# A change to a kernel

A Trainium2 kernel in Tile. Each change is traced through the code before it is run; then its result is given, and at the end why.

## The inputs

From the reference program:

~~~python
D_MODEL = 1024
BATCH = 1
SEQ = 128
DEPTH = 4
DEC_BATCH = 1
DEC_SEQ = 256
PAST_LEN = 128
GRID_W = 64
N_MIXERS = 3
N_MLA = (DEPTH + 2) // 3
N_HGRN = (DEPTH + 1) // 3
N_SWA = DEPTH // 3
MLA_HEADS = 8
MLA_Q_LORA = 512
MLA_KV_LORA = 256
MLA_NOPE_DIM = 128
MLA_ROPE_DIM = 64
MLA_V_DIM = 128
MLA_SCALE = (MLA_NOPE_DIM + MLA_ROPE_DIM) ** -0.5
HG_HEADS = 8
HG_DK = D_MODEL // HG_HEADS
HG_DV = D_MODEL // HG_HEADS
HG_CHUNK = 32
SWA_HEADS = 16
SWA_KV_HEADS = 4
SWA_GROUP = SWA_HEADS // SWA_KV_HEADS
SWA_HEAD_DIM = 64
SWA_WINDOW = 128
SWA_BLOCK = 128
SWA_SCALE = SWA_HEAD_DIM ** -0.5
D_FF = -(-8 * D_MODEL // (3 * 256)) * 256
Q_BLOCK = 128
ROPE_BASE = 10000.0
NORM_EPS = 1e-6
NEG_INF = -1e30
kernel_name = 'hybrid_dit_mla_hgrn2_swa_step'
F32 = jnp.float32
~~~

The reference program's inputs, by name, type and shape:

~~~text
x_prompt: float32 [1, 128, 1024]
x_sample: float32 [1, 256, 1024]
cache_mla_ckv: float32 [1, 2, 128, 256]
cache_mla_krope: float32 [1, 2, 128, 64]
state_hgrn: float32 [1, 1, 2, 8, 128, 128]
cache_swa_k: float32 [1, 1, 128, 4, 64]
cache_swa_v: float32 [1, 1, 128, 4, 64]
c: float32 [1, 1024]
c_ctx: float32 [1024]
ada_w: float32 [4, 1024, 6144]
ada_b: float32 [4, 6144]
norm_mix: float32 [4, 1024]
norm_ffn: float32 [4, 1024]
ffn_w_gate: float32 [4, 1024, 2816]
ffn_w_up: float32 [4, 1024, 2816]
ffn_w_down: float32 [4, 2816, 1024]
final_norm: float32 [1024]
mla_w_dq: float32 [2, 1024, 512]
mla_q_norm: float32 [2, 512]
mla_w_uq: float32 [2, 512, 1536]
mla_w_dkv: float32 [2, 1024, 320]
mla_kv_norm: float32 [2, 256]
mla_w_uk: float32 [2, 256, 1024]
mla_w_uv: float32 [2, 256, 1024]
mla_w_o: float32 [2, 1024, 1024]
hg_w_q: float32 [1, 1024, 1024]
hg_w_f: float32 [1, 2, 1024, 1024]
hg_w_i: float32 [1, 1024, 1024]
hg_w_g: float32 [1, 1024, 1024]
hg_o_norm: float32 [1, 128]
hg_w_o: float32 [1, 1024, 1024]
hg_lb_logits: float32 [2, 4, 1024]
swa_w_q: float32 [1, 1024, 1024]
swa_w_k: float32 [1, 1024, 256]
swa_w_v: float32 [1, 1024, 256]
swa_w_o: float32 [1, 1024, 1024]
swa_sink: float32 [1, 16]
~~~

## The kernel

This version passes the check below. Parts that the changes do not touch are left out, as marked.

~~~python
from contextlib import ExitStack, nullcontext
import ml_dtypes
import numpy as np
import concourse.bacc as _bacc
import concourse.bass as bass
import concourse.tile as tile
from concourse import mybir
from concourse.bass_utils import run_bass_kernel_spmd
F32 = mybir.dt.float32
F32R = mybir.dt.float32r
BF16 = mybir.dt.bfloat16
I32 = mybir.dt.int32
AF = mybir.ActivationFunctionType
ALU = mybir.AluOpType
AX = mybir.AxisListType
PSUM = bass.MemoryType.PSUM
P = 128
D = 1024
KD = 8
T = 384
TB = 386
NC = 128
DEPTH = 4
NFF = 22
EPS = 1e-6
GRID_W = 64
MLA_SCALE = 192 ** -0.5
SWA_SCALE = 64 ** -0.5
GROUPS = ((0, 0, NC), (1, NC, T))
SWAP16 = list(range(16, 32)) + list(range(16))
FEED = 0.5
WB = 3
RB = 4
AB = 3
LAG = 2
C_GAIN = 0
C_QN = 72
C_KVN = 80
C_ON = 84
C_SINK = 85
C_LB = 101
C_ADAB = 165
C_CC = 357
C_N = 373
def build(nc, tc, ia, oa, layers=range(DEPTH)):
    with ExitStack() as top:
        _build(nc, tc, ia, oa, layers, top)
def _build(nc, tc, ia, oa, layers, top):
    V, S, G, TE, SP = nc.vector, nc.scalar, nc.gpsimd, nc.tensor, nc.sync
    const = top.enter_context(tc.tile_pool(name="const", bufs=1))
    wp = top.enter_context(tc.tile_pool(name="wp", bufs=1))
    hp = top.enter_context(tc.tile_pool(name="hp", bufs=1))
    tp = top.enter_context(tc.tile_pool(name="tp", bufs=2))
    pacc = top.enter_context(tc.tile_pool(name="pacc", bufs=2, space=PSUM))
    patt = top.enter_context(tc.tile_pool(name="patt", bufs=3, space=PSUM))
    pmis = top.enter_context(tc.tile_pool(name="pmis", bufs=1, space=PSUM))
    def acc():
        return pacc.tile([P, 512], F32, tag="acc", name="acc")
    def scp():
        return patt.tile([P, 512], F32, tag="sc", name="scps")
    def ttp():
        return patt.tile([P, 512], F32, tag="tt", name="ttps", bufs=2)
    def misp():
        return pmis.tile([P, 512], F32, tag="mis", name="misps")
    rot = [0]
    def acc6():
        rot[0] += 1
        return (acc, scp)[rot[0] % 2]()
    cst = const.tile([P, C_N], F32, name="cst")
    SP.dma_start(out=cst, in_=ia["cst"])
    xT = const.tile([P, KD, T], F32, name="xT")
    idsel = const.tile([P, 134], F32, name="idsel")
    ident, sel4, sel2 = idsel[:, 0:128], idsel[:, 128:132], idsel[:, 132:134]
    gains = cst[:, C_GAIN:C_QN].rearrange("p (a k) -> p a k", k=8)
    epst = const.tile([P, 1], F32, name="epst")
    V.memset(epst, EPS)
    ones = {}
    for n in (1024, 512, 256, 128):
        ones[n] = const.tile([P, P], F32, name=f"ones{n}")
        G.memset(ones[n], 1.0 / n)
    cond = const.tile([P, 8, 32], F32, name="cond")
    V.memset(cond, 0.0)
    last_silu = [S.activation(out=cond[:, :, 0:2], in_=cst[:, C_CC:C_CC + 16].rearrange("p (k v) -> p k v", v=2),
                              func=AF.Silu)]
    cbc = const.tile([P, 2, 1024], F32, name="cbc")
    def ln_exp():
        with tc.issue_after(last_silu[0].ins):
            S.preload_act_table_set("natural_log_exp_and_others")
# ... lines 89 to 93 left out
    def wsplit(src, cols, keep=False):
        raw = wp.tile([P, 1024], F32, tag="raw", name="raw", bufs=RB)
        d = SP.dma_start(out=raw[:, :cols], in_=src)
        hi = wp.tile([P, 1024], F32R, tag="whi", name="whi", bufs=WB)
        lo = wp.tile([P, 1024], F32R, tag="wlo", name="wlo", bufs=WB)
        a = S.activation(out=hi[:, :cols], in_=raw[:, :cols], func=AF.Copy)
        b = V.tensor_tensor(out=lo[:, :cols], in0=raw[:, :cols], in1=hi[:, :cols].bitcast(F32), op=ALU.subtract)
        ada_tick(d.ins, a.ins, b.ins)
        return (hi, lo, raw) if keep else (hi, lo)
    def mm3(out, ah, al, bh, bl, start, stop):
        TE.matmul(out, lhsT=ah, rhs=bh, start=start, stop=False)
        TE.matmul(out, lhsT=ah, rhs=bl, start=False, stop=False)
        TE.matmul(out, lhsT=al, rhs=bh, start=False, stop=stop)
    def gemm(ps, w, n, xh, xl, k0=0, off=0, start=True, stop=True):
        hi, lo = w
        for k in range(n):
            c = slice(off + k * 128, off + (k + 1) * 128)
            mm3(ps, hi[:, c], lo[:, c], xh[:, k0 + k], xl[:, k0 + k],
                start and k == 0, stop and k == n - 1)
    def rstd_of(sumsq, n, r):
# ... lines 114 to 116 left out
        y = tp.tile([P, T], F32, tag="rsy", name="rsy", bufs=1)
        t = tp.tile([P, T], F32, tag="rst", name="rst", bufs=1)
        S.activation(out=r, in_=ps, func=AF.Ln, bias=epst)
        S.activation(out=y, in_=r, func=AF.Exp, scale=-0.5)
        V.tensor_tensor(out=t, in0=y, in1=y, op=ALU.mult)
        V.scalar_tensor_tensor(out=t, in0=ps, scalar=EPS, in1=t, op0=ALU.add, op1=ALU.mult)
        V.tensor_scalar(out=t, in0=t, scalar1=-0.5, scalar2=1.5, op0=ALU.mult, op1=ALU.add)
        V.tensor_tensor(out=r, in0=y, in1=t, op=ALU.mult)
        return r
    class SumSq:
        def __init__(self, tag, count, split=False):
            self.t = tp.tile([P, T], F32, tag="ss" + tag, name="ss" + tag, bufs=1)
            self.n = 0
            self.count = count
            self.split = split
            self.parts = [self.t]
        def add(self, src, bias=None):
            q = self.t if self.n == 0 else tp.tile([P, T], F32, tag="sq", name="sq")
            if bias is None:
                S.activation(out=q, in_=src, func=AF.Square)
            else:
                for v, c0, c1 in GROUPS:
                    S.activation(out=q[:, c0:c1], in_=src[:, c0:c1], func=AF.Square, bias=bias[:, v:v + 1])
            self.n += 1
            if self.n == self.count and self.split:
                self.parts.append(q)
            elif self.n > 1:
                V.tensor_tensor(out=self.t, in0=self.t, in1=q, op=ALU.add)
    mods = {}
    def mod_of(L):
        if L not in mods:
            mods[L] = const.tile([P, 6, 8, 2], F32, tag="mod", name="mod", bufs=2)
        return mods[L]
    def ada_pe(L, seg, tag, bufs, x_at=()):
        mod = mod_of(L)
        ps = ttp()
        for k in range(8):
# ... lines 154 to 156 left out
            raw = wp.tile([P, 1024], F32, tag=tag, name="araw", bufs=bufs)
# ... lines 158 to 162 left out
        sb = wp.tile([P, 1024], F32, tag=tag, name="adasb", bufs=bufs)[:, 0:512]
        S.activation(out=sb, in_=ps, func=AF.Copy)
# ... lines 165 to 169 left out
        bias = cst[:, b0:b0 + 8].rearrange("p (c j) -> p c j", j=4).unsqueeze(3).to_broadcast([P, 2, 4, 2])
        V.tensor_tensor(out=mod[:, seg].rearrange("p (c j) v -> p c j v", j=4), in0=src, in1=bias, op=ALU.add)
    def ada_pair(L, g, tag, bufs):
        mod = mod_of(L)
        ps = ttp()
        for k in range(8):
            for hf in range(2):
                raw = wp.tile([P, 1024], F32, tag=tag, name="araw", bufs=bufs)
# ... lines 178 to 184 left out
        sb = wp.tile([P, 1024], F32, tag=tag, name="adasb", bufs=bufs)[:, 0:512]
        S.activation(out=sb, in_=ps, func=AF.Copy)
# ... lines 187 to 190 left out
        dst = mod[:, 2 * g:2 * g + 2].rearrange("p s (c j) v -> p (s c) j v", j=4)
        b0 = C_ADAB + L * 48 + g * 16
        bias = cst[:, b0:b0 + 16].rearrange("p (c j) -> p c j", j=4).unsqueeze(3).to_broadcast([P, 4, 4, 2])
        V.tensor_tensor(out=dst, in0=src, in1=bias, op=ALU.add)
    prods, sums = [], []
    def ada_start(d):
        L, seg, k = feed.pop(0)
        raw = wp.tile([P, 1024], F32, tag="araw", name="araw", bufs=AB)
        with tc.issue_after(d) if d else nullcontext():
            SP.dma_start(out=raw, in_=ia["adaT"][L, seg * 8 + k])
        pr = wp.tile([P, 1024], F32, tag="apr", name="apr", bufs=1)
        G.tensor_tensor(out=pr, in0=raw, in1=cbc[:, 0], op=ALU.mult)
        G.tensor_tensor(out=raw, in0=raw, in1=cbc[:, 1], op=ALU.mult)
        prods.append([LAG, L, seg, k, (pr, raw)])
    def ada_sum(a):
        _, L, seg, k, pr = prods.pop(0)
        with tc.issue_after(a) if a else nullcontext():
            for v in range(2):
                S.activation(out=pr[v], in_=pr[v], func=AF.Copy, accum_out=mod_of(L)[:, seg, k, v:v + 1])
        if k == 7:
            sums.append([1, L, seg])
    def ada_bias(b):
        _, L, seg = sums.pop(0)
        b0 = C_ADAB + L * 48 + seg * 8
        mod = mods[L]
        with tc.issue_after(b) if b else nullcontext():
            V.tensor_tensor(out=mod[:, seg], in0=mod[:, seg],
                            in1=cst[:, b0:b0 + 8].unsqueeze(2).to_broadcast([P, 8, 2]), op=ALU.add)
    def ada_tick(d, a, b):
        while sums and sums[0][0] <= 0:
            ada_bias(b)
        while prods and prods[0][0] <= 0:
            ada_sum(a)
        for q in prods + sums:
            q[0] -= 1
        credit[0] += credit[1]
        while credit[0] >= 1.0 and feed:
            credit[0] -= 1.0
            ada_start(d)
    def ada_jobs(L, segs):
        feed.extend((L, seg, k) for seg in segs for k in range(8))
    def need(L, *segs):
        def late(q, o):
            return any(x[o] == L and x[o + 1] in segs for x in q)
        while late(feed, 0):
            ada_start(None)
        while late(prods, 1):
            ada_sum(None)
        while late(sums, 1):
            ada_bias(None)
    class Norm:
        def __init__(self, L, which):
            need(L, 3 * which + 1)
            self.L, self.which = L, which
            mod = mods[L]
            self.A = tp.tile([P, 8, 2], F32, tag="modA", name="modA")
            gi = L if which == 0 else 4 + L
            V.scalar_tensor_tensor(out=self.A, in0=mod[:, 3 * which + 1], scalar=1.0,
                                   in1=gains[:, gi].unsqueeze(2).to_broadcast([P, 8, 2]),
                                   op0=ALU.add, op1=ALU.mult)
            self.hh = hp.tile([P, KD, TB], F32R, tag="hh", name="hh")
            self.hl = hp.tile([P, KD, TB], F32R, tag="hl", name="hl")
            self.ss = SumSq("x", KD)
        def shift(self):
            need(self.L, 3 * self.which)
            B = mods[self.L][:, 3 * self.which]
            S.activation(out=self.hh[:, :, T:TB], in_=B, func=AF.Copy)
            V.tensor_tensor(out=self.hl[:, :, T:TB], in0=B, in1=self.hh[:, :, T:TB].bitcast(F32), op=ALU.subtract)
        def chunk(self, k):
            self.ss.add(xT[:, k])
            for v, c0, c1 in GROUPS:
                a = self.A[:, k, v:v + 1]
                S.activation(out=self.hh[:, k, c0:c1], in_=xT[:, k, c0:c1], func=AF.Copy, scale=a)
                V.scalar_tensor_tensor(out=self.hl[:, k, c0:c1], in0=xT[:, k, c0:c1], scalar=a,
                                       in1=self.hh[:, k, c0:c1].bitcast(F32), op0=ALU.mult, op1=ALU.subtract)
        def done(self):
            self.r = rstd_of(self.ss.parts, 1024, tp.tile([P, T], F32, tag="rh", name="rh", bufs=1))
        def proj(self, src, pool):
            if early:
                return early.pop(0)
            w = wsplit(src, 1024)
            ps = pool()
            gemm(ps[:, :TB], w, 8, self.hh, self.hl)
            b = tp.tile([P, 2], F32, tag="hb", name="hb", bufs=8)
            V.tensor_copy(out=b, in_=ps[:, T:TB])
            return self.scaled(ps), b
        def scaled(self, ps):
            t = tp.tile([P, T], F32, tag="ev", name="ev", bufs=3)
            V.tensor_tensor(out=t, in0=ps[:, :T], in1=self.r, op=ALU.mult)
            return t
    class Final:
        def __init__(self):
            self.ss = SumSq("x", KD, True)
        def shift(self):
            pass
        def chunk(self, k):
            self.ss.add(xT[:, k])
            S.activation(out=xT[:, k], in_=xT[:, k], func=AF.Copy, scale=gains[:, 8, k:k + 1])
        def done(self):
            self.r = rstd_of(self.ss.parts, 1024, tp.tile([P, T], F32, tag="rh", name="rh", bufs=1))
    def residual(L, which, m, ps, nxt):
        for v, c0, c1 in GROUPS:
            V.scalar_tensor_tensor(out=xT[:, m, c0:c1], in0=ps[:, c0:c1],
                                   scalar=mods[L][:, 3 * which + 2, m, v:v + 1],
                                   in1=xT[:, m, c0:c1], op0=ALU.mult, op1=ALU.add)
        nxt.chunk(m)
    def proj_out(L, src, oh, ol):
        while extra:
            extra.pop(0)()
        need(L, 2)
        nxt = Norm(L, 1)
        nxt.shift()
        for m in range(8):
            w = wsplit(src[m], 1024)
            ps = acc()
            gemm(ps[:, :T], w, 8, oh, ol)
            residual(L, 0, m, ps, nxt)
        nxt.done()
        return nxt
    def addb(eng, out, t, b, rows=slice(0, P), cols=(0, T)):
        for v, c0, c1 in GROUPS:
            c0, c1 = max(c0, cols[0]), min(c1, cols[1])
            if c0 >= c1:
                continue
            o = out[:, c0 - cols[0]:c1 - cols[0]]
            if eng is S:
                S.activation(out=o, in_=t[rows, c0:c1], func=AF.Identity, bias=b[rows, v:v + 1])
            else:
                eng.tensor_scalar(out=o, in0=t[rows, c0:c1], scalar1=b[rows, v:v + 1], scalar2=None, op0=ALU.add)
    def ohl():
        return (hp.tile([P, KD, T], F32R, tag="bh", name="oh"), hp.tile([P, KD, T], F32R, tag="bl", name="ol"))
    def to_tokens(dst, t, pool):
        ps = pool()
        for i in range(3):
            TE.transpose(ps[:, i * 128:(i + 1) * 128], t[:, i * 128:(i + 1) * 128], ident)
        S.activation(out=dst, in_=ps[:, :T].rearrange("p (t c) -> p t c", t=3), func=AF.Copy)
    def load_tab(pool):
        tab = pool.tile([P, 2, 256], F32, name="tab")
        SP.dma_start(out=tab, in_=ia["tab"][:, 0:512].rearrange("p (a t) -> p a t", a=2))
        return tab
    def rope(tab, dst, z, tmp_pool):
        sh = tmp_pool.tile([P, 256], F32, tag="rsh", name="rsh", bufs=1)
        V.stream_shuffle(out=sh, in_=z, mask=SWAP16)
        t1 = tmp_pool.tile([P, 256], F32, tag="rt1", name="rt1", bufs=1)
        G.tensor_tensor(out=t1, in0=z, in1=tab[:, 0], op=ALU.mult)
        V.tensor_tensor(out=sh, in0=sh, in1=tab[:, 1], op=ALU.mult)
        for d, rows in dst:
            V.tensor_tensor(out=d, in0=t1[rows], in1=sh[rows], op=ALU.add)
    def softmax_pt(pool, psA, psB, scale, sink, ptb):
        m3 = pool.tile([P, 3], F32, tag="m3", name="m3")
        V.tensor_reduce(out=m3[:, 0:1], in_=psA[:, 0:128], axis=AX.X, op=ALU.max)
        V.tensor_reduce(out=m3[:, 1:2], in_=psA[:, 128:512], axis=AX.X, op=ALU.max)
        V.tensor_reduce(out=m3[:, 2:3], in_=psB[:, 0:384], axis=AX.X, op=ALU.max)
        nm = pool.tile([P, 3], F32, tag="nm", name="nm")
        if sink is None:
            V.tensor_scalar(out=nm, in0=m3, scalar1=-scale, scalar2=None, op0=ALU.mult)
        else:
            V.tensor_scalar(out=nm, in0=m3, scalar1=-scale, scalar2=sink[1], op0=ALU.mult, op1=ALU.min)
        pr = pool.tile([P, 896], F32, tag="pr", name="pr")
        s3 = pool.tile([P, 3], F32, tag="s3", name="s3")
        for i, (src, c0, c1) in enumerate(((psA[:, 0:128], 0, 128), (psA[:, 128:512], 128, 512),
                                           (psB[:, 0:384], 512, 896))):
            S.activation(out=pr[:, c0:c1], in_=src, func=AF.Exp, scale=scale, bias=nm[:, i:i + 1],
                         accum_out=s3[:, i:i + 1])
        if sink is not None:
            es = pool.tile([P, 3], F32, tag="es", name="es")
            S.activation(out=es, in_=nm, func=AF.Exp, bias=sink[0])
            V.tensor_tensor(out=s3, in0=s3, in1=es, op=ALU.add)
        r3 = pool.tile([P, 3], F32, tag="r3", name="r3")
        V.reciprocal(out=r3, in_=s3)
        for i, (c0, c1) in enumerate(((0, 128), (128, 512), (512, 896))):
            V.tensor_scalar(out=pr[:, c0:c1], in0=pr[:, c0:c1], scalar1=r3[:, i:i + 1], scalar2=None,
                            op0=ALU.mult)
        pt = pool.tile([P, 896], F32, tag="pt", name="pt", bufs=ptb)
        order = [0, 1, 4, 2, 5, 3, 6]
        t1 = ttp()
        for i, b in enumerate(order[:4]):
            TE.transpose(t1[:, i * 128:(i + 1) * 128], pr[:, b * 128:(b + 1) * 128], ident)
        S.activation(out=pt[:, 0:512], in_=t1, func=AF.Copy)
        t2 = ttp()
        for i, b in enumerate(order[4:]):
            TE.transpose(t2[:, i * 128:(i + 1) * 128], pr[:, b * 128:(b + 1) * 128], ident)
        V.tensor_copy(out=pt[:, 512:896], in_=t2[:, 0:384])
        return pt
    def pv(out, v, c0, c1, pt, **kw):
        TE.matmul(out[:, 0:128], lhsT=v[:, 0, c0:c1], rhs=pt[:, 0:128], start=True, stop=True, **kw)
        for j in range(3):
            TE.matmul(out[:, 128:384], lhsT=v[:, 1 + j, c0:c1], rhs=pt[:, 128 + 256 * j:384 + 256 * j],
                      start=j == 0, stop=j == 2, **kw)
    def mla(L, j, H):
        with ExitStack() as es:
            p1 = es.enter_context(tc.tile_pool(name="mla1", bufs=1))
            p2 = es.enter_context(tc.tile_pool(name="mla2", bufs=2))
            tab = load_tab(p1)
            ckv = p1.tile([P, 2, 512], F32, name="ckv")
            SP.dma_start(out=ckv[:, :, 384:512], in_=ia["cckv"][j])
            kr = [p1.tile([P, 512], F32, name=f"kr{e}") for e in range(2)]
# ... lines 388 to 391 left out
            for b in range(2):
                t, hb = H.proj(ia["dkv"][j, b], acc6)
                kss.add(t, hb)
                c = C_KVN + 2 * j + b
                for v, c0, c1 in GROUPS:
                    V.tensor_scalar(out=ckv[:, b, c0:c1], in0=t[:, c0:c1], scalar1=hb[:, v:v + 1],
                                    scalar2=cst[:, c:c + 1], op0=ALU.add, op1=ALU.mult)
            rk = rstd_of(kss.parts, 256, p1.tile([P, T], F32, tag="rq", name="rk"))
            ch = p1.tile([P, 2, 512], F32R, name="ch")
            cl = p1.tile([P, 2, 512], F32R, name="cl")
# ... lines 402 to 405 left out
            SP.dma_start(out=oa["o_ckv"][j], in_=ckv[:, :, 0:NC])
            t, hb = H.proj(ia["dkv"][j, 2], acc6)
            for e in range(2):
                rows = slice(64 * e, 64 * e + 64)
                addb(S, kr[e][rows], t, hb, rows, (0, NC))
            z = p2.tile([P, 256], F32, tag="z", name="z")
            addb(S, z, t, hb, cols=(NC, T))
            rope(tab, [(kr[e][64 * e:64 * e + 64, NC:T], slice(64 * e, 64 * e + 64)) for e in range(2)], z, p2)
            SP.dma_start(out=oa["o_krope"][j], in_=kr[0][0:64, 0:NC])
            qss = SumSq("m", 4)
            qh = p1.tile([P, 4, T], F32R, name="qh")
            ql = p1.tile([P, 4, T], F32R, name="ql")
            for b in range(4):
                t, hb = H.proj(ia["dq"][j, b], acc6)
                qss.add(t, hb)
                c = C_QN + 4 * j + b
                for v, c0, c1 in GROUPS:
                    V.tensor_scalar(out=t[:, c0:c1], in0=t[:, c0:c1], scalar1=hb[:, v:v + 1],
                                    scalar2=cst[:, c:c + 1], op0=ALU.add, op1=ALU.mult)
                S.activation(out=qh[:, b], in_=t, func=AF.Copy)
                V.tensor_tensor(out=ql[:, b], in0=t, in1=qh[:, b].bitcast(F32), op=ALU.subtract)
            rq = rstd_of(qss.parts, 512, p1.tile([P, T], F32, tag="rq", name="rq"))
            oh, ol = ohl()
            vh = [hp.tile([P, 4, 512], F32, tag=n, name="v") for n in ("hh", "hl")]
            uqw = {}
            for hpair in range(4):
                if extra:
                    extra.pop(0)()
                if hpair % 2 == 0:
                    hf = hpair // 2
                    wh, wl = wsplit(ia["uv"][j, hf], 1024)
                    for t in range(4):
                        ps = acc()
                        for k in range(2):
                            c = slice(k * 512, (k + 1) * 512)
# ... lines 441 to 447 left out
                for b in range(3):
                    gb = 3 * hpair + b
                    if gb % 2 == 0:
                        uqw = wsplit(ia["uq"][j, gb // 2], 1024)
                    ps = acc()
                    gemm(ps[:, :T], uqw, 4, qh, ql, off=(gb % 2) * 512)
                    qt = p2.tile([P, T], F32, tag="qn", name="qn", bufs=5)
                    if b < 2:
                        V.tensor_tensor(out=qt, in0=ps[:, :T], in1=rq, op=ALU.mult)
                    else:
                        V.tensor_tensor(out=qt[:, :NC], in0=ps[:, :NC], in1=rq[:, :NC], op=ALU.mult)
                        z = p2.tile([P, 256], F32, tag="z", name="z")
                        V.tensor_tensor(out=z, in0=ps[:, NC:T], in1=rq[:, NC:T], op=ALU.mult)
                        rope(tab, [(qt[:, NC:T], slice(0, P))], z, p2)
                    qn.append(qt)
                for e in range(2):
                    h = 2 * hpair + e
                    ps = acc()
                    off = (h % 4) * 256
                    gemm(ps, ukw, 2, ch, cl, off=off)
                    kn = p2.tile([P, 512], F32, tag="kn", name="kn")
                    S.activation(out=kn, in_=ps, func=AF.Copy)
                    psA, psB = scp(), scp()
                    for out, qs, ks in ((psA[:, 0:128], 0, slice(0, 128)), (psA[:, 128:512], 1, slice(128, 512)),
# ... lines 472 to 474 left out
                        TE.matmul(out, lhsT=qn[2][:, qc], rhs=kr[e][:, ks], start=False, stop=True)
                    pt = softmax_pt(p2, psA, psB, MLA_SCALE, None, 1)
                    po = misp()
                    pv(po, vh[h // 4], h % 4 * 128, (h % 4 + 1) * 128, pt)
# ... lines 479 to 481 left out
    def swa(L, H):
        with ExitStack() as es:
            p1 = es.enter_context(tc.tile_pool(name="swa1", bufs=1))
            p2 = es.enter_context(tc.tile_pool(name="swa2", bufs=2))
            tab = load_tab(p1)
            bm = p1.tile([P, 384], BF16, name="bm")
            SP.dma_start(out=bm, in_=ia["bm"])
            nsink = p1.tile([P, 16], F32, name="nsink")
            V.tensor_scalar(out=nsink, in0=cst[:, C_SINK:C_SINK + 16], scalar1=-1.0, scalar2=None, op0=ALU.mult)
            kz = [[p1.tile([P, 512], F32, name=f"kz{b}{e}") for e in range(2)] for b in range(2)]
            v = p1.tile([P, 4, 256], F32, name="sv")
            SP.dma_start(out=v[:, 3], in_=ia["cv"])
            for b in range(2):
                t, hb = H.proj(ia["sk"][b], acc6)
                for e in range(2):
                    rows = slice(64 * e, 64 * e + 64)
                    V.memset(kz[b][e][64 * (1 - e):64 * (1 - e) + 64, :], 0.0)
                    SP.dma_start(out=kz[b][e][rows, 384:512], in_=ia["ck"][b, rows])
                    addb(S, kz[b][e][rows], t, hb, rows, (0, NC))
                z = p2.tile([P, 256], F32, tag="z", name="z")
                addb(S, z, t, hb, cols=(NC, T))
                rope(tab, [(kz[b][e][64 * e:64 * e + 64, NC:T], slice(64 * e, 64 * e + 64)) for e in range(2)], z, p2)
                for e in range(2):
                    rows = slice(64 * e, 64 * e + 64)
                    SP.dma_start(out=oa["o_sk"][b, rows], in_=kz[b][e][rows, 0:NC])
            for b in range(2):
                t, hb = H.proj(ia["sv"][b], acc6)
                addb(V, t, t, hb)
                to_tokens(v[:, 0:3, b * 128:(b + 1) * 128], t, acc6)
            SP.dma_start(out=oa["o_sv"], in_=v[:, 0])
            oh, ol = ohl()
            for blk in range(8):
                b = blk // 4
                t, hb = H.proj(ia["sq"][blk], acc)
                qt = p2.tile([P, T], F32, tag="qt", name="qt")
                addb(S, qt, t, hb, cols=(0, NC))
                z = p2.tile([P, 256], F32, tag="z", name="z")
                addb(S, z, t, hb, cols=(NC, T))
                rope(tab, [(qt[:, NC:T], slice(0, P))], z, p2)
                pts = []
                for e in range(2):
# ... lines 523 to 530 left out
                    sk = (cst[:, C_SINK + si:C_SINK + si + 1], nsink[:, si:si + 1])
                    pts.append(softmax_pt(p2, psA, psB, SWA_SCALE, sk, 2))
                po = misp()
                for e in range(2):
# ... lines 535 to 539 left out
    def lower_bounds(p1):
        lg = cst[:, C_LB:C_LB + 64].rearrange("p (d a h) -> p d a h", d=2, a=4)
        mx = p1.tile([P, 2, 8], F32, name="lbmx")
        V.tensor_tensor(out=mx, in0=lg[:, :, 0], in1=lg[:, :, 1], op=ALU.max)
        for a in (2, 3):
            V.tensor_tensor(out=mx, in0=mx, in1=lg[:, :, a], op=ALU.max)
        e = p1.tile([P, 2, 4, 8], F32, name="lbe")
        V.tensor_tensor(out=e, in0=lg, in1=mx.unsqueeze(2).to_broadcast([P, 2, 4, 8]), op=ALU.subtract)
        S.activation(out=e, in_=e, func=AF.Exp)
        sm = p1.tile([P, 2, 8], F32, name="lbs")
        V.tensor_tensor(out=sm, in0=e[:, :, 0], in1=e[:, :, 1], op=ALU.add)
        for a in (2, 3):
            V.tensor_tensor(out=sm, in0=sm, in1=e[:, :, a], op=ALU.add)
        V.reciprocal(out=sm, in_=sm)
        p0 = p1.tile([P, 2, 8], F32, name="lbp0")
        V.tensor_tensor(out=p0, in0=e[:, :, 0], in1=sm, op=ALU.mult)
        lb = p1.tile([P, 2, 8], F32, name="lb")
        V.tensor_tensor(out=lb, in0=e[:, :, 1], in1=sm, op=ALU.mult)
        V.tensor_tensor(out=lb, in0=lb, in1=p0, op=ALU.add)
        V.tensor_tensor(out=lb, in0=lb, in1=p0, op=ALU.subtract)
        om = p1.tile([P, 2, 8], F32, name="lbom")
        V.tensor_scalar(out=om, in0=lb, scalar1=-1.0, scalar2=1.0, op0=ALU.mult, op1=ALU.add)
        return lb, om
    def rsqrt_small(pool, x):
        n = x.shape[-1]
        V.tensor_scalar(out=x, in0=x, scalar1=1.0 / P, scalar2=EPS, op0=ALU.mult, op1=ALU.add)
        t = pool.tile([P, n], I32, tag="rqt", name="rqt")
        V.tensor_scalar(out=t, in0=x.bitcast(I32), scalar1=1, scalar2=None, op0=ALU.logical_shift_right)
        y = pool.tile([P, n], F32, tag="rqy", name="rqy")
        V.tensor_scalar(out=y.bitcast(I32), in0=t, scalar1=-1, scalar2=0x5f3759df, op0=ALU.mult, op1=ALU.add)
        q = pool.tile([P, n], F32, tag="rqq", name="rqq")
        for _ in range(3):
            V.tensor_tensor(out=q, in0=y, in1=y, op=ALU.mult)
            V.scalar_tensor_tensor(out=q, in0=q, scalar=-0.5, in1=x, op0=ALU.mult, op1=ALU.mult)
            V.scalar_tensor_tensor(out=y, in0=q, scalar=1.5, in1=y, op0=ALU.add, op1=ALU.mult)
        return y
    def hgrn(L, H):
        with ExitStack() as es:
            p1 = es.enter_context(tc.tile_pool(name="hg1", bufs=1))
            p2 = es.enter_context(tc.tile_pool(name="hg2", bufs=2))
            lm = p1.tile([P, 7, 128], mybir.dt.uint8, name="lm")
            lw = wp.tile([P, 1024], I32, tag="araw", name="lw", bufs=AB)
            SP.dma_start(out=lw[:, 0:896], in_=ia["lm"].rearrange("p a s -> p (a s)"))
            V.tensor_copy(out=lm.rearrange("p a s -> p (a s)"), in_=lw[:, 0:896])
            one = p1.tile([P, 1], F32, name="one")
            V.memset(one, 1.0)
            lb, om = lower_bounds(p1)
            oh, ol = ohl()
            for hpair in range(4):
                q = p1.tile([P, 2, T], F32, tag="q", name="q")
                g = p1.tile([P, 2, T], F32, tag="g", name="g")
                K2 = p2.tile([P, 2, 2, T], F32, tag="K2", name="K2")
                f2 = p1.tile([P, 2, 2, T], F32, tag="f2", name="f2")
                Q2 = p1.tile([P, 2, 2, T], F32, tag="Q2", name="Q2")
                v = p1.tile([P, 3, 256], F32, tag="v", name="hv")
                def head_proj(i, e):
                    h = 2 * hpair + e
                    t, hb = H.proj(ia["hw"][i, h], acc)
                    if i == 4:
                        addb(V, t, t, hb)
                        to_tokens(v[:, :, e * 128:(e + 1) * 128], t, acc)
                        return
                    sg = p2.tile([P, T], F32, tag="sg", name="sg", bufs=1)
                    for vv, c0, c1 in GROUPS:
                        last_silu[0] = S.activation(out=sg[:, c0:c1], in_=t[:, c0:c1], func=AF.Sigmoid,
                                                    bias=hb[:, vv:vv + 1])
                    if i in (0, 3):
                        for vv, c0, c1 in GROUPS:
                            V.scalar_tensor_tensor(out=(q if i == 0 else g)[:, e, c0:c1], in0=t[:, c0:c1],
                                                   scalar=hb[:, vv:vv + 1], in1=sg[:, c0:c1],
                                                   op0=ALU.add, op1=ALU.mult)
                    else:
                        d = i - 1
                        V.tensor_scalar(out=f2[:, d, e], in0=sg, scalar1=om[:, d, h:h + 1],
                                        scalar2=lb[:, d, h:h + 1], op0=ALU.mult, op1=ALU.add)
                        S.activation(out=K2[:, d, e], in_=f2[:, d, e], func=AF.Identity, scale=-1.0, bias=one)
                for i in (1, 2, 0, 4, 3):
                    for e in range(2):
                        head_proj(i, e)
                st = p1.tile([P, 2, 2, 128], F32, tag="st", name="st")
                for d in range(2):
                    SP.dma_start(out=st[:, d], in_=ia["st"][d, 2 * hpair:2 * hpair + 2].rearrange("h k v -> k h v"))
                att = p1.tile([P, 2, 3, 128], F32, tag="attm", name="attm")
                K = [K2[:, d].rearrange("p e t -> p (e t)") for d in range(2)]
                Q = [Q2[:, 1 - d].rearrange("p e t -> p (e t)") for d in range(2)]
                f = [f2[:, d].rearrange("p e t -> p (e t)") for d in range(2)]
                qf = q.rearrange("p e t -> p (e t)")
                def level(Lt, rhs, mask):
                    for e in range(2):
                        ps = scp()
                        for t in range(3):
                            tt = slice(t * 128, (t + 1) * 128)
                            TE.matmul(ps[:, tt], lhsT=Lt[:, e, tt], rhs=rhs(e, t), start=True, stop=True)
                        pv3 = ps[:, :T].rearrange("p (t s) -> p t s", t=3)
                        if mask is None:
                            V.tensor_tensor(out=att[:, e], in0=pv3,
                                            in1=ident.unsqueeze(1).to_broadcast([P, 3, 128]), op=ALU.mult)
                        else:
                            V.copy_predicated(out=att[:, e],
                                              mask=lm[:, mask].unsqueeze(1).to_broadcast([P, 3, 128]), data=pv3)
                Lt = p2.tile([P, 2, T], F32, tag="Lt", name="Lt")
                V.tensor_tensor(out=Lt, in0=K2[:, 0], in1=K2[:, 1], op=ALU.add)
                level(Lt, lambda e, t: q[:, e, t * 128:(t + 1) * 128], None)
                for d in range(2):
                    V.tensor_tensor(out=Q[d], in0=qf, in1=f[d], op=ALU.mult)
                Fprev = f2.rearrange("p d e t -> p d (e t)")
                for i in range(7):
                    hs = 1 << i
                    n = 768 // (2 * hs)
                    def half(t, x):
                        return t.rearrange("p (n two h) -> p n two h", two=2, h=hs)[:, :, x]
                    Lt = p2.tile([P, 2, T], F32, tag="Lt", name="Lt")
                    Lf = Lt.rearrange("p e t -> p (e t)")
                    for d in range(2):
                        S.activation(out=half(Lf, d), in_=half(K[d], d), func=AF.Copy)
                    def rhs(e, t):
                        base = Q2[:, 0, e, t * 128:(t + 1) * 128]
                        return bass.AP(tensor=base.tensor, offset=base.offset,
                                       ap=[list(base.ap[0]), [2 * hs, 64 // hs], [768 + hs, 2], [1, hs]])
                    level(Lt, rhs, i)
                    Fh = Fprev.rearrange("p d (n two) -> p d n two", two=2)
                    Fn = p1.tile([P, 2, n], F32, tag=f"F{i}", name="F")
                    def edge(d, x):
                        return Fh[:, d, :, x].unsqueeze(2).to_broadcast([P, n, hs])
                    G.tensor_tensor(out=half(K[0], 0), in0=half(K[0], 0), in1=edge(0, 1), op=ALU.mult)
                    V.tensor_tensor(out=half(K[1], 1), in0=half(K[1], 1), in1=edge(1, 0), op=ALU.mult)
                    V.tensor_tensor(out=half(Q[0], 1), in0=half(Q[0], 1), in1=edge(0, 0), op=ALU.mult)
                    V.tensor_tensor(out=half(Q[1], 0), in0=half(Q[1], 0), in1=edge(1, 1), op=ALU.mult)
                    V.tensor_tensor(out=Fn, in0=Fh[:, :, :, 0], in1=Fh[:, :, :, 1], op=ALU.mult)
                    Fprev = Fn
                s1 = p1.tile([P, 2, 2, 128], F32, tag="s1", name="s1")
                for e in range(2):
                    ps = ttp()
                    for d in range(2):
                        for t in range(2):
                            tk = t * (1 + d)
                            TE.transpose(ps[:, (2 * d + t) * 128:(2 * d + t + 1) * 128],
                                         K2[:, d, e, tk * 128:(tk + 1) * 128], ident)
                    kt = p2.tile([P, 512], F32, tag="kt", name="kt", bufs=1)
                    S.activation(out=kt, in_=ps, func=AF.Copy)
                    ps = ttp()
                    vc = slice(e * 128, (e + 1) * 128)
                    for d in range(2):
                        for t in range(2):
                            c = slice((2 * d + t) * 128, (2 * d + t + 1) * 128)
                            TE.matmul(ps[:, c], lhsT=kt[:, c], rhs=v[:, t * (1 + d), vc], start=True, stop=True)
                    so = p1.tile([P, 2, 128], F32, tag="so", name="so")
                    for d in range(2):
                        S.activation(out=so[:, d], in_=ps[:, 2 * d * 128:(2 * d + 1) * 128], func=AF.Copy)
                        SP.dma_start(out=oa["o_st"][d, 2 * hpair + e], in_=so[:, d])
                        fc = 3 * e + 1 + d
                        V.scalar_tensor_tensor(out=s1[:, d, e], in0=st[:, d, e], scalar=Fprev[:, d, fc:fc + 1],
                                               in1=ps[:, (2 * d + 1) * 128:(2 * d + 2) * 128],
                                               op0=ALU.mult, op1=ALU.add)
                m6 = p2.tile([P, 6], F32, tag="m6", name="m6")
                pos = []
                for e in range(2):
                    vc = slice(e * 128, (e + 1) * 128)
                    po = scp()
                    for t in range(3):
                        tt = slice(t * 128, (t + 1) * 128)
                        TE.matmul(po[:, tt], lhsT=att[:, e, t], rhs=v[:, t, vc], start=True, stop=t == 0)
                        if t > 0:
                            sf = st if t == 1 else s1
                            sb = s1 if t == 1 else st
                            TE.matmul(po[:, tt], lhsT=Q2[:, 1, e, tt], rhs=sf[:, 0, e], start=False, stop=False)
                            TE.matmul(po[:, tt], lhsT=Q2[:, 0, e, tt], rhs=sb[:, 1, e], start=False, stop=True)
                    sq = tp.tile([P, T], F32, tag="sq", name="sq")
                    for t in range(3):
                        tt = slice(t * 128, (t + 1) * 128)
                        S.activation(out=sq[:, tt], in_=po[:, tt], func=AF.Square,
                                     accum_out=m6[:, 3 * e + t:3 * e + t + 1])
                    pos.append(po)
                r6 = rsqrt_small(p2, m6)
                for e in range(2):
                    h = 2 * hpair + e
                    o = p2.tile([P, T], F32, tag="o", name="o", bufs=1)
                    for t in range(3):
                        tt = slice(t * 128, (t + 1) * 128)
                        S.activation(out=o[:, tt], in_=pos[e][:, tt], func=AF.Copy, scale=r6[:, 3 * e + t:3 * e + t + 1])
                    ps = ttp()
                    for t in range(3):
                        tt = slice(t * 128, (t + 1) * 128)
                        TE.transpose(ps[:, tt], o[:, tt], ident)
                    o2 = p2.tile([P, T], F32, tag="o2", name="o2", bufs=1)
                    V.scalar_tensor_tensor(out=o2, in0=ps[:, :T], scalar=cst[:, C_ON:C_ON + 1], in1=g[:, e],
                                           op0=ALU.mult, op1=ALU.mult)
                    S.activation(out=oh[:, h], in_=o2, func=AF.Copy)
                    V.tensor_tensor(out=ol[:, h], in0=o2, in1=oh[:, h].bitcast(F32), op=ALU.subtract)
            ln_exp()
            return proj_out(L, ia["ho"], oh, ol)
    def ffn(L, H, make_next):
        with ExitStack() as es:
            p1 = es.enter_context(tc.tile_pool(name="ff1", bufs=1))
            p2 = es.enter_context(tc.tile_pool(name="ff2", bufs=2))
            if not started:
                started.append(1)
                SP.dma_start(out=cbc, in_=ia["cbc"])
                last_silu[0] = S.activation(out=cbc, in_=cbc, func=AF.Silu)
                credit[1] = FEED
            bh, bl = ohl()
            ah = p1.tile([P, NFF - KD, T], F32R, name="ah")
            al = p1.tile([P, NFF - KD, T], F32R, name="al")
            for f in range(NFF):
                tg, bg = H.proj(ia["gu"][L, f, 0], acc)
                tu, bu = H.proj(ia["gu"][L, f, 1], scp)
                s = p2.tile([P, T], F32, tag="s", name="s")
                for v, c0, c1 in GROUPS:
                    last_silu[0] = S.activation(out=s[:, c0:c1], in_=tg[:, c0:c1], func=AF.Silu, bias=bg[:, v:v + 1])
                for v, c0, c1 in GROUPS:
                    V.scalar_tensor_tensor(out=s[:, c0:c1], in0=tu[:, c0:c1], scalar=bu[:, v:v + 1],
                                           in1=s[:, c0:c1], op0=ALU.add, op1=ALU.mult)
                dh, dl = (bh[:, f], bl[:, f]) if f < KD else (ah[:, f - KD], al[:, f - KD])
                S.activation(out=dh, in_=s, func=AF.Copy)
                V.tensor_tensor(out=dl, in0=s, in1=dh.bitcast(F32), op=ALU.subtract)
            ln_exp()
            need(L, 5)
            nxt = make_next()
            nxt.shift()
            for m in range(8):
                ps = acc6()
                for k0, n in ((0, 8), (8, 8), (16, 6)):
                    w = wsplit(ia["dn"][L, m, :, k0 * 128:(k0 + n) * 128], n * 128)
                    xh, xl, kk = (bh, bl, 0) if k0 == 0 else (ah, al, k0 - KD)
                    gemm(ps[:, :T], w, n, xh, xl, k0=kk, start=k0 == 0, stop=k0 == 16)
                residual(L, 1, m, ps, nxt)
            nxt.done()
            return nxt
# ... lines 768 to 776 left out
    H = Norm(layers[0], 0)
    lead = 3 if layers[0] == 0 else 0
    firsts = [wsplit(ia["dkv"][0, b], 1024, True) for b in range(lead)]
    for k in range(KD):
# ... lines 781 to 783 left out
    for hi, lo, _ in firsts:
# ... lines 785 to 790 left out
    if lead:
        bp = tp.tile([P, T], F32, tag="sq", name="bp")[:, 0:256].rearrange("p (k c) -> p k c", c=32)
        V.memset(bp, 0.0)
        V.tensor_copy(out=bp[:, :, 0:2], in_=mods[0][:, 0])
        ps = ttp()
        for b in range(lead):
            for k in range(8):
# ... lines 798 to 801 left out
        sb = tp.tile([P, T], F32, tag="sq", name="bsb")
        S.activation(out=sb, in_=ps[:, 0:T], func=AF.Copy)
        pt = misp()
        for b in range(lead):
            TE.matmul(pt[:, 2 * b:2 * b + 2], lhsT=sb[:, b * 128:(b + 1) * 128], rhs=sel2, start=True, stop=True)
            hb = tp.tile([P, 2], F32, tag="hb", name="hb", bufs=8)
            V.tensor_copy(out=hb, in_=pt[:, 2 * b:2 * b + 2])
            early.append((heads[b], hb))
    for n, L in enumerate(layers):
        if L % 3 == 0:
            H = mla(L, L // 3, H)
        elif L % 3 == 1:
            H = hgrn(L, H)
        else:
            H = swa(L, H)
        H = ffn(L, H, (lambda: Norm(layers[n + 1], 0)) if n + 1 < len(layers) else Final)
    for k0, k1 in ((0, 2), (2, 4), (4, 6), (6, 7), (7, 8)):
        (G if k0 == 6 else V).tensor_tensor(out=xT[:, k0:k1], in0=xT[:, k0:k1],
                                            in1=H.r.unsqueeze(1).to_broadcast([P, k1 - k0, T]), op=ALU.mult)
        (S if k0 in (2, 6) else SP).dma_start(out=oa["o_y"][:, k0:k1], in_=xT[:, k0:k1])
def _blk(w):
    k, m = w.shape
    return np.ascontiguousarray(w.reshape(k // 128, 128, m // 128, 128).transpose(2, 1, 0, 3)
                                .reshape(m // 128, 128, k))
def _mov(w, n):
    k, m = w.shape
    kc = 1024 // n
    a = w.reshape(k // (128 * kc), kc, 128, m // n, n).transpose(3, 0, 2, 1, 4)
    return np.ascontiguousarray(a.reshape(m // n, k // (128 * kc), 128, 1024))
def _fm(a):
    return np.moveaxis(a.reshape(a.shape[:-1] + (a.shape[-1] // 128, 128)), -1, 0).reshape(128, -1)
SWA_ORDER = [4 * (2 * b + e) + r for b in range(2) for r in range(4) for e in range(2)]
def _tables():
    inv = (np.float32(10000.0) ** (-np.arange(16, dtype=np.float32) / np.float32(16))).astype(np.float32)
    t = np.arange(256)
    pos = np.stack([t // GRID_W, t % GRID_W]).astype(np.float32)
    ang = (pos[:, None, :] * inv[None, :, None]).astype(np.float32).astype(np.float64)
    cos, sin = np.cos(ang), np.sin(ang)
    c64 = np.concatenate([np.concatenate([cos[a], cos[a]]) for a in range(2)])
    s64 = np.concatenate([np.concatenate([-sin[a], sin[a]]) for a in range(2)])
    i = np.arange(128)
    sel4 = (i[:, None] % 64) == np.array([0, 1, 32, 33])[None]
    sel2 = (i[:, None] % 32) == np.arange(2)[None]
    tab = np.concatenate([np.tile(c64, (2, 1)), np.tile(s64, (2, 1)), np.eye(128), sel4, sel2],
                         axis=1).astype(np.float32)
    neg = -1e30
    bm = np.concatenate([np.eye(128), np.where(i[None, :] > i[:, None], neg, 0.0),
                         np.where(i[None, :] < i[:, None], neg, 0.0)], axis=1).astype(ml_dtypes.bfloat16)
    x = i[:, None] ^ i[None, :]
    lm = np.stack([(x >> b) == 1 for b in range(7)], axis=1).astype(np.int32)
    return tab, bm, lm
def layout(a, L0=0):
# ... lines 854 to 857 left out
    cst = np.concatenate([
        _fm(np.concatenate([a["norm_mix"], a["norm_ffn"], a["final_norm"][None]])),
        _fm(a["mla_q_norm"]), _fm(a["mla_kv_norm"]), _fm(a["hg_o_norm"]),
        np.broadcast_to(sink[None], (128, 16)), _fm(a["hg_lb_logits"]), _fm(a["ada_b"]),
        np.stack([a["c_ctx"], a["c"][0]], axis=0).reshape(2, 8, 128).transpose(2, 1, 0).reshape(128, 16),
    ], axis=1)
# ... lines 864 to 867 left out
    cc = np.concatenate([a["c_ctx"], a["c"][0]])
    d["cbc"] = np.ascontiguousarray(np.broadcast_to(cc[None], (128, 2048)).reshape(128, 2, 1024))
    d["gu"] = np.stack([np.stack([_blk(a["ffn_w_gate"][L]), _blk(a["ffn_w_up"][L])], axis=1) for L in range(DEPTH)])
    d["dn"] = np.stack([_blk(a["ffn_w_down"][L]) for L in range(DEPTH)])
# ... lines 872 to 885 left out
    d["ckr"] = np.ascontiguousarray(a["cache_mla_krope"][0].transpose(0, 2, 1))
    d["hw"] = np.stack([_blk(w) for w in (a["hg_w_q"][0], a["hg_w_f"][0, 0], a["hg_w_f"][0, 1], a["hg_w_g"][0], a["hg_w_i"][0])])
    d["ho"] = _blk(a["hg_w_o"][0])
    d["st"] = a["state_hgrn"][0, 0]
# ... lines 890 to 896 left out
OUTS = {"o_y": (128, 8, T), "o_ckv": (2, 128, 2, 128), "o_krope": (2, 64, 128), "o_st": (2, 8, 128, 128),
        "o_sk": (2, 128, 128), "o_sv": (128, 256)}
def unlayout(r):
    y = np.ascontiguousarray(r["o_y"].transpose(2, 1, 0).reshape(T, D))
    ckv = r["o_ckv"].transpose(0, 3, 2, 1).reshape(1, 2, 128, 256)
    krope = r["o_krope"].transpose(0, 2, 1).reshape(1, 2, 128, 64)
    st = r["o_st"].reshape(1, 1, 2, 8, 128, 128)
    sk = r["o_sk"].transpose(2, 0, 1).reshape(1, 1, 128, 4, 64)
    sv = r["o_sv"].reshape(1, 1, 128, 4, 64)
    return tuple(np.ascontiguousarray(z) for z in (y[None, :NC], y[None, NC:], ckv, krope, st, sk, sv))
def kernel(**inputs):
    ins = layout(inputs)
    nc = _bacc.Bacc("TRN2", target_bir_lowering=False, num_devices=1)
    ia = {k: nc.dram_tensor(k, v.shape, mybir.dt.from_np(v.dtype), kind="ExternalInput").ap()
          for k, v in ins.items()}
    oa = {k: nc.dram_tensor(k, s, F32, kind="ExternalOutput").ap() for k, s in OUTS.items()}
    with tile.TileContext(nc) as tc:
        build(nc, tc, ia, oa)
    nc.finalize()
    r = run_bass_kernel_spmd(nc, [ins], core_ids=[0])
    return unlayout({k: r.results[0][k] for k in OUTS})
~~~

## The check

Each version is built for the chip and then run in the instruction-level simulator with its race detector on. The run must end, and the outputs must be finite and agree with the reference within bounds. A version can fail by a data race, a semaphore race, a deadlock, NaN or inf, wrong values, a read of memory that it has not written, or a refusal by the build. The simulator fills memory that was never written with NaN and refuses most reads of bytes that still belong to an earlier tile. Tile gives a tile its slot at its first write; tiles of one tag take their slots in the order in which the code first writes them, while other ready work may be reordered; a deadlock over slots is found when the kernel is built. The race detector takes semaphore waits and drains, with what follows from them, as order. Queue order serves between TensorE's matmuls and transposes, except in the row-tile case below; on another engine it does not order a compute instruction's write after an earlier compute instruction's read, whatever the distance. It also counts as data races, when nothing orders them, two engines on one PSUM bank and 32-partition quadrant, reads included; two matmuls from different row tiles of one tiling mode into one bank and quadrant; and two Pool instructions in which different Q7 cores both read or both write the same 16 partitions, the cores being counted from each operand's start partition. A wait on an engine's compute instruction covers its earlier compute instructions. Most reads of SBUF or PSUM bytes last written under another tensor's name are refused, padding included.

## Change 1, to the kernel above

~~~diff
--- before.py
+++ after.py
@@ -585,37 +585,44 @@
             V.memset(one, 1.0)
             lb, om = lower_bounds(p1)
             oh, ol = ohl()
-            for hpair in range(4):
-                q = p1.tile([P, 2, T], F32, tag="q", name="q")
-                g = p1.tile([P, 2, T], F32, tag="g", name="g")
-                K2 = p2.tile([P, 2, 2, T], F32, tag="K2", name="K2")
-                f2 = p1.tile([P, 2, 2, T], F32, tag="f2", name="f2")
+            ev = {}
+            def head_proj(hpair, i, e, D):
+                h = 2 * hpair + e
+                if e == 0:
+                    if i == 1:
+                        D["K2"] = p2.tile([P, 2, 2, T], F32, tag="K2", name="K2")
+                        D["f2"] = p1.tile([P, 2, 2, T], F32, tag="f2", name="f2")
+                    elif i == 0:
+                        D["q"] = p1.tile([P, 2, T], F32, tag="q", name="q")
+                    elif i == 3:
+                        D["g"] = p1.tile([P, 2, T], F32, tag="g", name="g")
+                    elif i == 4:
+                        D["v"] = p1.tile([P, 3, 256], F32, tag="v", name="hv")
+                t, hb = H.proj(ia["hw"][i, h], acc)
+                if ev:
+                    dst, tv = ev.pop(0)
+                    to_tokens(dst, tv, ttp)
+                if i == 4:
+                    addb(V, t, t, hb)
+                    ev[0] = (D["v"][:, :, e * 128:(e + 1) * 128], t)
+                    return
+                sg = p2.tile([P, T], F32, tag="sg", name="sg", bufs=1)
+                for vv, c0, c1 in GROUPS:
+                    last_silu[0] = S.activation(out=sg[:, c0:c1], in_=t[:, c0:c1], func=AF.Sigmoid,
+                                                bias=hb[:, vv:vv + 1])
+                if i in (0, 3):
+                    for vv, c0, c1 in GROUPS:
+                        V.scalar_tensor_tensor(out=D["q" if i == 0 else "g"][:, e, c0:c1], in0=t[:, c0:c1],
+                                               scalar=hb[:, vv:vv + 1], in1=sg[:, c0:c1],
+                                               op0=ALU.add, op1=ALU.mult)
+                else:
+                    d = i - 1
+                    V.tensor_scalar(out=D["f2"][:, d, e], in0=sg, scalar1=om[:, d, h:h + 1],
+                                    scalar2=lb[:, d, h:h + 1], op0=ALU.mult, op1=ALU.add)
+                    S.activation(out=D["K2"][:, d, e], in_=D["f2"][:, d, e], func=AF.Identity, scale=-1.0, bias=one)
+            def scan(hpair, D):
+                q, f2, K2 = D["q"], D["f2"], D["K2"]
                 Q2 = p1.tile([P, 2, 2, T], F32, tag="Q2", name="Q2")
-                v = p1.tile([P, 3, 256], F32, tag="v", name="hv")
-                def head_proj(i, e):
-                    h = 2 * hpair + e
-                    t, hb = H.proj(ia["hw"][i, h], acc)
-                    if i == 4:
-                        addb(V, t, t, hb)
-                        to_tokens(v[:, :, e * 128:(e + 1) * 128], t, acc)
-                        return
-                    sg = p2.tile([P, T], F32, tag="sg", name="sg", bufs=1)
-                    for vv, c0, c1 in GROUPS:
-                        last_silu[0] = S.activation(out=sg[:, c0:c1], in_=t[:, c0:c1], func=AF.Sigmoid,
-                                                    bias=hb[:, vv:vv + 1])
-                    if i in (0, 3):
-                        for vv, c0, c1 in GROUPS:
-                            V.scalar_tensor_tensor(out=(q if i == 0 else g)[:, e, c0:c1], in0=t[:, c0:c1],
-                                                   scalar=hb[:, vv:vv + 1], in1=sg[:, c0:c1],
-                                                   op0=ALU.add, op1=ALU.mult)
-                    else:
-                        d = i - 1
-                        V.tensor_scalar(out=f2[:, d, e], in0=sg, scalar1=om[:, d, h:h + 1],
-                                        scalar2=lb[:, d, h:h + 1], op0=ALU.mult, op1=ALU.add)
-                        S.activation(out=K2[:, d, e], in_=f2[:, d, e], func=AF.Identity, scale=-1.0, bias=one)
-                for i in (1, 2, 0, 4, 3):
-                    for e in range(2):
-                        head_proj(i, e)
                 st = p1.tile([P, 2, 2, 128], F32, tag="st", name="st")
                 for d in range(2):
                     SP.dma_start(out=st[:, d], in_=ia["st"][d, 2 * hpair:2 * hpair + 2].rearrange("h k v -> k h v"))
@@ -642,6 +649,7 @@
                 level(Lt, lambda e, t: q[:, e, t * 128:(t + 1) * 128], None)
                 for d in range(2):
                     V.tensor_tensor(out=Q[d], in0=qf, in1=f[d], op=ALU.mult)
+                yield
                 Fprev = f2.rearrange("p d e t -> p d (e t)")
                 for i in range(7):
                     hs = 1 << i
@@ -667,6 +675,8 @@
                     V.tensor_tensor(out=half(Q[1], 0), in0=half(Q[1], 0), in1=edge(1, 1), op=ALU.mult)
                     V.tensor_tensor(out=Fn, in0=Fh[:, :, :, 0], in1=Fh[:, :, :, 1], op=ALU.mult)
                     Fprev = Fn
+                    yield
+                v = D["v"]
                 s1 = p1.tile([P, 2, 2, 128], F32, tag="s1", name="s1")
                 for e in range(2):
                     ps = ttp()
@@ -691,6 +701,7 @@
                         V.scalar_tensor_tensor(out=s1[:, d, e], in0=st[:, d, e], scalar=Fprev[:, d, fc:fc + 1],
                                                in1=ps[:, (2 * d + 1) * 128:(2 * d + 2) * 128],
                                                op0=ALU.mult, op1=ALU.add)
+                yield
                 m6 = p2.tile([P, 6], F32, tag="m6", name="m6")
                 pos = []
                 for e in range(2):
@@ -711,6 +722,8 @@
                                      accum_out=m6[:, 3 * e + t:3 * e + t + 1])
                     pos.append(po)
                 r6 = rsqrt_small(p2, m6)
+                yield
+                g = D["g"]
                 for e in range(2):
                     h = 2 * hpair + e
                     o = p2.tile([P, T], F32, tag="o", name="o", bufs=1)
@@ -726,6 +739,22 @@
                                            op0=ALU.mult, op1=ALU.mult)
                     S.activation(out=oh[:, h], in_=o2, func=AF.Copy)
                     V.tensor_tensor(out=ol[:, h], in0=o2, in1=oh[:, h].bitcast(F32), op=ALU.subtract)
+                yield
+            prev = cur = None
+            for hpair in range(4):
+                D = {}
+                for slot in range(10):
+                    head_proj(hpair, (1, 2, 0, 4, 3)[slot // 2], slot % 2, D)
+                    if slot < 6:
+                        if prev:
+                            next(prev)
+                    else:
+                        if slot == 6:
+                            cur = scan(hpair, D)
+                        next(cur)
+                prev = cur
+            for _ in prev:
+                pass
             ln_exp()
             return proj_out(L, ia["ho"], oh, ol)
     def ffn(L, H, make_next):
~~~

### Trace

1. The diff, in order.
 - Hunk 1: the per-pair body becomes `head_proj(hpair, i, e, D)` and a generator `scan(hpair, D)`. K2, f2, q, g, v keep their shapes and tags but are created at `e == 0` of their projection. The V-token transposes are deferred through `ev` and move from `acc` to `ttp`.
 - Hunk 2: a `yield` after the two `Q[d]` products.
 - Hunk 3: a `yield` inside the level loop, then `v = D["v"]`.
 - Hunk 4: a `yield` after s1.
 - Hunk 5: a `yield` after r6, then `g = D["g"]`.
 - Hunk 6: a `yield` after the oh/ol writes, and a driver with ten slots per pair.

2. `ev`. It is a dict, and `ev.pop(0)` removes key 0, matching `ev[0] = (...)`. Slot 6 (i=4, e=0) stores the first t. Slot 7 projects, pops it into `to_tokens`, then stores e=1. Slot 8 (i=3, e=0) pops that. The v slices are thus written before slot 9. The held t has tag "ev" with bufs=3, and only one newer t is created before its transpose, so no slot cycle forms. Its bias add on VectorE precedes the transpose in the code, and Tile orders that pair.

3. `to_tokens(..., ttp)`. The tile is [P,512] F32, one bank, with two slots under "tt". Three transposes write columns 0 to 383 and ScalarE reads `ps[:, :T]`, the same 384. The scan's own tt tiles are opened and consumed within one segment, so none spans a yield with a pending read. This closes.

4. Does a bufs=1 tile of the next pair get its first write while the old scan still needs the old tile?
 - f2 is rewritten at slot 0 of the next pair. The old f2 is read in segment 1 (the Q products) and in level 0 through Fprev, which runs at slot 7 of its own pair. Closed.
 - q is rewritten at slot 4; the old q is read only in segment 1, at slot 6 of its pair. Closed.
 - K2 has two slots. Pair 1 takes the second while pair 0's levels go on; pair 2 takes pair 0's slot after its transposes in segment 9.
 - v, st, att and Q2 are rewritten from slot 6. Their last old reads are the po matmuls in segment 10, whose position is counted next.

5. The segments of one scan:
 - 1: st, att, first level, Q products
 - 2 to 8: the seven levels, i = 0 to 6, since the yield sits in the loop body after `Fprev = Fn`
 - 9: kt, so, s1
 - 10: po, m6, r6
 - 11: o, transposes, `oh[:, h]` and `ol[:, h]`
 The count is 1 + 7 + 1 + 1 + 1 = 11 segments, so 11 `next` calls are needed to run the last one.

6. The driver, pair 0. `prev` is None, so slots 0 to 5 call nothing. Slot 6 creates `cur` and calls `next`: segment 1. Slots 7, 8 and 9 run segments 2, 3 and 4, which are levels 0, 1 and 2. Then `prev = cur`.
 Pair 1, slots 0 to 5: six calls on pair 0's generator, running segments 5, 6, 7, 8 (levels 3 to 6), 9 and 10. The total is 4 + 6 = 10. The generator is now suspended at the yield after `r6 = rsqrt_small(p2, m6)`.
 In step 4, v/st/att/Q2 therefore had their last reads at slot 5, before their reuse from slot 6 on. Those tags close.

7. Who runs segment 11 of pair 0? Slots 6 to 9 of pair 1 call only `next(cur)`, and `cur` was replaced at slot 6. At the end of pair 1, `prev = cur` drops the last reference to pair 0's generator. Nothing resumes it. Closing a suspended generator does not execute the statements after its yield, so no instructions are traced for that segment.

8. Middle trip, pair 2: slots 0 to 5 take pair 1's generator through segment 10, then it is dropped as well. Last trip, pair 3: slots 0 to 5 do the same to pair 2. Pair 3's own generator has four calls done. `for _ in prev: pass` then exhausts it, through segments 5 to 11. Only this pair reaches
 `S.activation(out=oh[:, h], in_=o2, func=AF.Copy)`
 with h = 6 and 7. The subtraction into ol is likewise only for 6 and 7.

9. Does another line write heads 0 to 5 of oh and ol? They come from one `ohl()` call before the pair loop, tags "bh" and "bl", shape [P, 8, 384] F32R in `hp` with bufs=1. No memset exists, and no other write of these two names appears in `hgrn`. `proj_out(L, ia["ho"], oh, ol)` calls `gemm(ps[:, :T], w, 8, oh, ol)`, whose loop takes k = 0 to 7 and reads `xh[:, k0 + k]` and `xl[:, k0 + k]`. Its first matmul, at m = 0 and k = 0, streams `oh[:, 0]`. That is 384 × 4 = 1536 bytes per partition never written under this tile.

10. What lies in those bytes? The hp slot for "bh" was last used by the layer 0 FFN's `bh, bl = ohl()`, where `bh[:, f]` was written for f = 0 to 7. The oh tile takes the slot over at its own first write, pair 3's head 6. The bytes of head 0 still belong to the FFN's earlier tile. The check refuses such a read; it does not go on to finite numbers.

11. Could the build stop first over slots? po tiles of pairs 0 to 2 have their matmuls and the Square reads as accessors, all in segment 10, so their release does not await the missing segment. g of those pairs has only writes, and its next first write at slot 8 follows them. "o" and "o2" appear only for pair 3. Lt (two slots), kt, s1, m6 and the F tags are first written and last read in code order, with no pending reader behind a new writer. No cycle appears.

12. Space, operands and races. No new tag or larger shape is added. The new `to_tokens` operands are the PSUM output and ScalarE evacuation already legal for their engines. `ln_exp()` now follows the drained scan; its anchor is pair 3's last Sigmoid, earlier on ScalarE, so no backward edge forms. The name `D` as a dict is local to `hgrn`.

13. Weighing. The slot reuse and deferred transposes close. The missing eleventh call is fixed by Python control flow and holds on every schedule: heads 0 to 5 of oh and ol stay unwritten. The forecast is that the build goes through and the simulator refuses the hgrn output projection's first read of `oh[:, 0]`. Wrong values or NaN would arise only if that read were allowed.

Verdict before the run: it reads memory that it has not written, or goes out of bounds (chance of passing: 2 in 100).

### Result

The version read memory that it had not written, or went out of bounds.

~~~text
RuntimeError: Attempt to read data for sbuf tensor oh_4623 (id: 705) accessed memory that's potentially conflicting with
  - oh_1883 (line 321, 
~~~

## Trying a fix

Steps 6 to 10 found it: `oh_4623` is the oh tile of `hgrn`, read at head 0; `oh_1883` is likely layer 0's `bh`. The message is cut after line 321. A repair must supply pair n's eleventh `next`, before g is rewritten at slot 8.

~~~diff
--- before.py
+++ after.py
@@ -746,8 +746,8 @@
                 for slot in range(10):
                     head_proj(hpair, (1, 2, 0, 4, 3)[slot // 2], slot % 2, D)
-                    if slot < 6:
+                    if slot < 7:
                         if prev:
                             next(prev)
-                    else:
+                    if slot >= 6:
                         if slot == 6:
                             cur = scan(hpair, D)
~~~

Pairs 0 to 2 now get 4 + 7 = 11 calls, so all eight heads of oh and ol are written; the final loop still drains pair 3. At slot 6 the old g and both po tiles are read before the new g at slot 8 and the new scan's first `scp()`. No tile or shape is added. What remains is a scheduling fault in the interleaved scans that the refused read hid, which the slot orders above make unlikely. Chance of passing: 90 in 100.

The patched version passed the check.

The run confirms that seven calls in slots 0 to 6 complete pairs 0 to 2, and that the refused read hid no further fault that the check finds; the patched version was not run on a chip. The patch cures the fault and gives up nothing of the interleaving. Dropping the `yield` after `r6 = rsqrt_small(p2, m6)` would leave ten segments for the ten calls, so an eleventh `next` is not the only possible repair; this is untested here.

## Why change 1 failed

The deciding rule comes from Python and the code: a generator runs only as far as its `next` calls take it, and `prev = cur` drops a suspended one without running the rest. Before the change the stores into oh and ol stood in the plain loop body, so each pair wrote its two heads before the next pair began.

On a chip, by the code, heads 0 to 5 are never computed and the output projection would multiply leftover data: wrong results, not run.

The trace in hindsight. The forecast was right. Steps 5 to 7 decided it, and steps 9 and 10 followed this to the refused read. The verdict did not rest on left-out lines. The result settles that the build finished without a slot deadlock, as step 11 expected, and that the read was refused before any NaN or wrong value was reported. That the older tile is the FFN's, as step 10 says, follows from the tag order; the message, as far as it is printed, shows only its name and a line number. The patched version passed with the eleventh call added, which bears out the count of segments against calls.

To carry over. When a loop body becomes a generator advanced by hand, count its yield-delimited segments and the `next` calls each instance gets before its reference is replaced. Then check which tile regions the last segment alone writes.
